# A change to a kernel

A Trainium2 kernel in raw Bass. Each change is traced through the code before it is run; then its result is given, and at the end why.

## The inputs

From the reference program:

~~~python
D_MODEL = 1024
BATCH = 1
SEQ = 256
DEPTH = 2
N_MEM = 256
N_EVEN = (DEPTH + 1) // 2
N_ODD = DEPTH // 2
EPS = 1e-6
ROPE_THETA = 10000.0
GLA_HEADS = 4
GLA_DK = D_MODEL // 16
GLA_DV = D_MODEL // 8
GLA_GATE_RANK = 16
GLA_TAU = 16.0
GLA_CHUNK = 64
SB_HEADS = 8
SB_DH = D_MODEL // 16
SB_Q_BLOCK = 128
MOBA_HEADS = 8
MOBA_DH = D_MODEL // 16
MOBA_BLOCK = 256
MOBA_TOPK = 3
MOBA_Q_BLOCK = 64
RG_WIDTH = D_MODEL // 2
RG_BLOCKS = 8
RG_BDIM = RG_WIDTH // RG_BLOCKS
RG_CONV = 4
RG_C = 8.0
XA_HEADS = 4
XA_DH = D_MODEL // 8
PEER_HEADS = 8
PEER_NKEYS = 128
PEER_N = PEER_NKEYS * PEER_NKEYS
PEER_DQ = D_MODEL // 4
PEER_TOPK = 16
PEER_T_BLOCK = 128
EVEN_WIDTHS = (GLA_HEADS * GLA_DK, GLA_HEADS * GLA_DK, GLA_HEADS * GLA_DV, GLA_HEADS * GLA_DV,
               GLA_GATE_RANK, SB_HEADS * SB_DH, SB_HEADS * SB_DH, SB_HEADS * SB_DH)
EVEN_IN = sum(EVEN_WIDTHS)
EVEN_OUT = GLA_HEADS * GLA_DV + SB_HEADS * SB_DH
ODD_IN = sum(ODD_WIDTHS)
~~~

The reference program's inputs, by name, type and shape:

~~~text
x: float32 [1, 256, 1024]
mem: float32 [1, 256, 1024]
positions: int32 [1, 256]
ev_norm: float32 [1, 1024]
ev_w_in: float32 [1, 1024, 3088]
ev_gla_gate_up: float32 [1, 16, 256]
ev_gla_gate_b: float32 [1, 256]
ev_gla_out_norm: float32 [1, 128]
ev_w_out: float32 [1, 1024, 1024]
od_norm: float32 [1, 1024]
od_w_in: float32 [1, 1024, 2560]
od_q_norm: float32 [1, 64]
od_k_norm: float32 [1, 64]
od_conv_w: float32 [1, 4, 512]
od_conv_b: float32 [1, 512]
od_gate_a_w: float32 [1, 8, 64, 64]
od_gate_a_b: float32 [1, 512]
od_gate_x_w: float32 [1, 8, 64, 64]
od_gate_x_b: float32 [1, 512]
od_lambda: float32 [1, 512]
od_w_out: float32 [1, 1024, 1024]
xa_norm: float32 [2, 1024]
xa_mem_norm: float32 [2, 1024]
xa_wq: float32 [2, 1024, 512]
xa_wkv: float32 [2, 1024, 1024]
xa_q_norm: float32 [2, 128]
xa_k_norm: float32 [2, 128]
xa_wo: float32 [2, 512, 1024]
ffn_norm: float32 [2, 1024]
peer_wq: float32 [2, 1024, 2048]
peer_subkeys: float32 [2, 8, 2, 128, 128]
peer_u: float32 [2, 16384, 1024]
peer_v: float32 [2, 16384, 1024]
~~~

## The kernel

This version passes the check below. Parts that the changes do not touch are left out, as marked.

~~~python
import math
from contextlib import ExitStack
import concourse.bass as bass
import numpy as np
from concourse import mybir
D = 1024
T = 256
M = 256
P = 128
KC = D // P
TT = T // P
LAYERS = 2
# ... lines 13 to 24 left out
PAIRS = PE_H * PE_K
EV = dict(gq=0, gk=256, gv=512, gr=1024, gg=1536, sq=1552, sk=2064, sv=2576)
# ... lines 27 to 32 stand in the diff
                  ("gate_b", 2), ("gla_out_norm", 1), ("mo_q_norm", 1), ("mo_k_norm", 1),
# ... lines 34 to 39 left out
CONSTS = {}
# ... lines 41 to 45 left out
SLOTS = 8
UNITS = PAIRS * TT
# ... lines 48 to 51 left out
FIRST_FROM = (-108, -4)
# ... lines 53 to 65 stand in the diff
    return len(EARLY_HEADS) + 1 + (l * UNITS + u - PAIRS) // PAIRS
def lists_ready(l, u):
    if l == 0 and u < PAIRS:
        return groups_routed(l, u)
    return len(EARLY_HEADS) + 1 + (l * UNITS + u - PAIRS) // 32
def level_pairs(t):
    r = list(level_range(t))
    return [r[i:i + 2] for i in range(0, len(r), 2)]
# ... lines 74 to 79 left out
def constants():
    c = np.zeros((P, NCONST), np.float32)
    def put(name, a):
        at, n = CONSTS[name]
# ... lines 84 to 89 left out
    for m in range(P):
        half = m % 64 // 32
# ... lines 92 to 103 left out
def weight_blocks(d):
# ... lines 105 to 119 left out
    for t in range(TT):
# ... lines 121 to 125 left out
def ring_places(blocks):
# ... lines 127 to 151 stand in the diff
    jobs = [(44, f"out{e}.0"), (48, f"out{e}.1"), (53, f"mean_xa{e}"), (56, f"xq{e}"), (61, f"xqn{e}"),
            (64, f"xs{e}.0"), (64, f"xs{e}.1"), (68, f"xt{e}.0"), (68, f"xt{e}.1"), (70, f"xm{e}"),
            (72, f"xo{e}.0"), (74, f"xo{e}.1"), (77, f"mean_ffn{e}"), (80, f"pq{e}.0")]
    if l == t == 0:
        jobs += [(82, f"pq{e}.h"), (83, f"ps{e}.0")]
    jobs += [(84, f"pq{e}.1"), (85, f"ps{e}.{'0' if l or t else 'h'}"), (85, f"xr{e}.0"), (88, f"pq{e}.2"), (89, f"ps{e}.1"),
             (89, f"xr{e}.1"), (92, f"pq{e}.3"), (93, f"ps{e}.2"), (97, f"ps{e}.3")]
    return jobs
# ... lines 160 to 187 left out
def trunk(nc, d, out_d):
# ... lines 189 to 192 left out
    BLOCKS = weight_blocks(d)
    AT = {name: b for b, (name, _, _) in enumerate(BLOCKS)}
    PLACE = ring_places(BLOCKS)
    with ExitStack() as ctx:
        def sb(name, shape, dt=F):
            return ctx.enter_context(nc.sbuf_tensor(name, shape, dt))
        def sem(name):
            return ctx.enter_context(nc.semaphore(name))
        xT = sb("xT", [P, KC, T])
        hT = sb("hT", [P, KC, T])
# ... lines 203 to 205 left out
        ring = sb("ring", [P, RING, BLOCK])
        arena = sb("arena", [P, 16384])
# ... lines 208 to 228 left out
        def const(name):
            at, n = CONSTS[name]
            return cst[:, at:at + n]
        def vec(name):
            at, n = VECS[name]
# ... lines 234 to 247 left out
        slot = [arena[:, j * 2 * D:(j + 1) * 2 * D] for j in range(SLOTS)]
        yrow = late[:, D:2 * D]
        dots = red[:, PAIRS:2 * PAIRS]
# ... lines 251 to 256 stand in the diff
        hh = heads_of(h_flat[:, 0:1024])
        mixh = heads_of(late[:, 0:1024])
        sqh, sqf = heads_of(sqb[:, 0:1024]), heads_of(h_flat[:, 1024:2048])
        FIRST = [(arena[:, 0:BLOCK], arena[:, BLOCK:2 * BLOCK]), (ring[:, 2, :], spare)]
        sqT = [heads_of(f[:, 1536:2048]) for f, _ in FIRST]
        skT = [heads_of(xrow[:, 1, 0:512]), heads_of(FIRST[1][0][:, 2048:2560])]
        sv = [xrow[:, 1, 512:1024], FIRST[1][0][:, 2560:3072]]
        gqk = [heads_of(f[:, 0:512]) for f, _ in FIRST]
        gv = [yrow[:, 0:512], FIRST[1][0][:, 512:1024]]
# ... lines 266 to 270 left out
        go, gsq, groot = [f[:, 2048:2560] for f, _ in FIRST], [f[:, 2560:3072] for f, _ in FIRST], [s[:, 0:512] for _, s in FIRST]
# ... lines 272 to 299 left out
        diag = level_flat.rearrange('p (n m) -> p n m', m=P)[:, 0:DIAGS, :]
# ... lines 301 to 307 stand in the diff
        masks_in = sem("masks_in")
# ... lines 309 to 328 left out
        half_sq, half_root, half_ready = ([sem(f"half_{what}_{at}") for at in ("mix", "xa", "ffn")]
# ... lines 330 to 341 left out
        gathered = [sem(f"gathered{j}") for j in range(SLOTS)]
# ... lines 343 to 347 left out
        stored = sem("stored")
        block = ctx.enter_context(nc.Block())
        def full(eng, name):
            b, n = JOB[name]
            eng.wait_ge(psum_full[b], n + 1)
            return psum[:, b, :]
        def bank_free(name):
            return psum_free[JOB[name][0]]
        def copied(eng, *names):
            for name in names:
                b, n = JOB[name]
                eng.wait_ge(psum_free[b], n + 1)
        def half(ap, t):
            return ap[:, :, t * P:(t + 1) * P]
# ... lines 362 to 365 left out
        KIND = {"ev": 0, "od": 0, "xa": 1, "ffn": 2}
# ... lines 367 to 374 left out
        def slot_of(u):
            return (u + 1) % SLOTS
        def landed(eng, l, u):
            eng.wait_ge(gathered[slot_of(u)], 16 * (l * UNITS // SLOTS + u // SLOTS + 1))
        def taken(eng, l, u):
            for r in range(2):
                eng.wait_ge(expert_mm[r], l * UNITS + u + 1)
        @block.sync
        def _(sp):
            at, _ = CONSTS["levels"]
            sp.dma_start(half(xT, 0), d["xT"][0]).then_inc(in_x, 16)
            sp.dma_start(cst[:, 0:2 * P], d["consts"][:, 0:2 * P]).then_inc(in_small, 16)
            sp.dma_start(vecs[:], d["vecs"]).then_inc(in_small, 16)
            def load(b):
                name, src, _ = BLOCKS[b]
                s, _, before = PLACE[b]
                if before is not None:
# ... lines 392 to 398 stand in the diff
            sp.dma_start(gate_up[:], d["gate_up"]).then_inc(in_gate, 16)
            load(1)
            sp.dma_start(cst[:, 2 * P:at], d["consts"][:, 2 * P:at]).then_inc(in_rest, 16)
            load(2)
            load(3)
            sp.dma_start(cst[:, at:NCONST], d["consts"][:, at:NCONST]).then_inc(in_mem, 16)
            sp.dma_start(memT[:], d["memT"]).then_inc(in_mem, 16)
            sp.dma_start(half(xT, 1), d["xT"][1]).then_inc(in_mem, 16)
            sp.dma_start(w_rg[:], d["rg_gates"]).then_inc(in_mem, 16)
            sp.dma_start(sinT[:].bitcast(I32), d["positions"].to_broadcast([P, T])).then_inc(in_mem, 16)
            for b in range(RING, len(BLOCKS)):
                load(b)
                if BLOCKS[b][0] == "out010":
                    full(sp, f"zr.1.{sb_rounds(1) - 1}")
                    sp.dma_start(masks[1], d["consts"][:, at:NCONST]).then_inc(masks_in, 16)
                for l in range(LAYERS):
                    for t in range(TT):
                        if BLOCKS[b][0] == f"pq{l}{t}0":
# ... lines 417 to 425 stand in the diff
            clock = [FIRST_FROM[0]]
            def until(g):
                while clock[0] <= g:
                    yield
# ... lines 430 to 435 left out
                return psum[:, b, :], psum_full[b]
# ... lines 437 to 448 stand in the diff
                                  const("swap") if b else ident)
                    last.then_inc(done, 1)
            def experts(l, t, fronts, previous=None):
# ... lines 452 to 457 stand in the diff
                        for r in range(2):
                            rows_in = slice(64 * r, 64 * r + 64)
                            col = 64 * (r ^ b)
                            last = mm(acc[b][0][col:col + 64], diag[rows_in, u % DIAGS, rows_in],
                                      v[rows_in, b * BANK:(b + 1) * BANK], k == 0, k == PAIRS - 1)
                            if b == 1:
# ... lines 464 to 472 stand in the diff
                    pe.sem_inc(done, 1)
            def column_means(name, l, t):
                kind = KIND[name]
                o, done = job(f"mean_{name}{l}{t}" if kind else f"mean_{name}.{t}")
                for c in range(KC):
                    if c % 4 == 0:
                        pe.wait_ge(half_sq[kind], 2 * (2 * l + t) + c // 4 + 1)
                    last = mm(o[:, 0:P], ones, (sqf if name == "ev" else sqh)[:, c, :], c == 0, c == KC - 1)
                last.then_inc(done, 1)
            def features4(name, block_name, width, col, src, nk, beats, norm=None, between=None):
                for j in range(4):
                    yield from until(beats[j])
                    if j == 0:
                        o, done = job(name)
                        w = weights(block_name, width)
                    for k in range(nk):
                        if norm and j == 0:
                            pe.wait_ge(half_ready[norm[0]], KC * norm[1] + k + 1)
                        last = mm(o[:, j * P:(j + 1) * P], w[:, k, col + j * P:col + (j + 1) * P], src[:, k, :],
                                  k == 0, k == nk - 1)
                    if j == 3:
                        last.then_inc(done, 1)
                    if between and j in between:
                        yield from between[j]()
            def rows4(name, block_name, first):
                for k in range(KC):
                    if k % 2 == 0:
                        yield from until(first + k // 2)
                    if k == 0:
                        o, done = job(name)
                        w = weights(block_name)
# ... lines 504 to 531 stand in the diff
                    return slice(c, c + P)
                def rows_of(h):
                    return slice(64 * (h % 2), 64 * (h % 2) + 64)
# ... lines 535 to 541 stand in the diff
                        for i, h in mine:
# ... lines 543 to 549 stand in the diff
                        rem = soft[p % 2]
# ... lines 551 to 558 left out
                    if p:
                        pe.wait_ge(sb_wt, sb_count(t, p - 1))
                        if p == 1:
                            copied(pe, f"sv.{t}")
                        o, done = job(f"so.{t}.{p - 1}")
                        for i, h in enumerate(sb_heads(t, p - 1)):
                            for kt in range(tiles):
                                last = mm(o[rows_of(h), i * P:(i + 1) * P], sv[kt][:, h * 64:(h + 1) * 64],
# ... lines 567 to 574 stand in the diff
                    last = mm(o[:, a * P:(a + 1) * P], gate_up[:, a * P:(a + 1) * P], ggT[t][0:GLA_RANK, :])
# ... lines 576 to 580 left out
                for j, levels in enumerate(level_pairs(t)):
# ... lines 582 to 598 left out
                for h in range(4):
                    a, par = h // 2, h % 2
# ... lines 601 to 609 left out
            def memory0():
# ... lines 611 to 614 left out
                mm(o[:, 0:T], ones, red[:]).then_inc(done, 1)
# ... lines 616 to 626 left out
                for i in range(2):
                    yield from until(g + 36)
# ... lines 629 to 635 stand in the diff
                            w = weights("xv0")
# ... lines 637 to 639 left out
            def memory1():
                at = MEMORY_FROM
# ... lines 642 to 668 left out
            def later(t):
                g = LATER_FROM[t]
                def beats(first):
                    return [g + first + j for j in range(4)]
# ... lines 673 to 743 left out
            def tail(l, t):
                g, q = tail_from(l, t), 2 * l + t
                e = f"{l}{t}"
                def beats(first, step=1):
                    return [g + first + j // (2 if step == 0 else 1) for j in range(4)]
# ... lines 749 to 759 left out
                yield from features4(f"xq{e}", f"xq{e}", 512, 0, hh, KC, beats(56), (KIND["xa"], q))
# ... lines 761 to 764 left out
                yield from until(g + 64)
# ... lines 766 to 772 stand in the diff
                        last = mm(o[:, i * M:(i + 1) * M], xqh[:, 2 * j + i, :], knT[:, 2 * j + i, :])
# ... lines 774 to 776 left out
                for j in range(2):
# ... lines 778 to 781 left out
                            last = nc.tensor.transpose(o[:, c:c + P], xph[:, 2 * j + i, m * P:(m + 1) * P], ident)
# ... lines 783 to 788 stand in the diff
                        last = mm(o[:, h * P:(h + 1) * P], vM[:, m, h * P:(h + 1) * P], xpth[:, h, m, :], m == 0, m == 1)
# ... lines 790 to 792 left out
                for b in range(2):
                    yield from features4(f"xo{e}.{b}", f"xo{e}", 1024, 512 * b, oh, XA_H, beats(72 + 2 * b, 0))
# ... lines 795 to 810 left out
                def first_heads():
                    w = weights(f"pq{e}0")
                    for i, part in enumerate(("0", "h")):
                        o, done = job(f"pq{e}.{part}")
                        for j in range(2):
                            for k in range(KC):
                                if i == j == 0:
                                    pe.wait_ge(half_ready[KIND["ffn"]], KC * q + k + 1)
# ... lines 819 to 859 left out
        def _(act):
            count = [0]
            clock = [FIRST_FROM[0]]
            def until(g):
                while clock[0] <= g:
                    yield
# ... lines 866 to 875 left out
            def copy_out(name, dst, scale=1.0):
# ... lines 877 to 882 left out
                fn(dst, o, ACT.Copy, scale=scale).then_inc(bank_free(name), 1)
            def squares(name, l, t, i):
                dst = (sqf if name == "ev" else sqh)[:, 4 * i:4 * i + 4, :]
                fn(dst, half(xT, t)[:, 4 * i:4 * i + 4, :], ACT.Square).then_inc(half_sq[KIND[name]], 1)
            def root(name, job_name):
                o = full(act, job_name)
                fn(rstdh[:], o[:, 0:P], ACT.Ln, scale=1.0 / D, bias=EPS).then_inc(bank_free(job_name), 1)
                copied(act, job_name)
                fn(rstdh[:], rstdh[:], ACT.Exp, scale=-0.5).then_inc(half_root[KIND[name]], 1)
# ... lines 892 to 902 left out
            def exponentials(first, n, of):
                act.wait_ge(top_ready, of + 1)
                fn(top[:, first:first + n, :], top[:, first:first + n, :], ACT.Exp).then_inc(top_exp, 1)
            def rows_out(l, t, before):
                if before:
                    full(act, f"back{before[0]}.{before[1]}.1")
                for b in range(2):
                    o = full(act, f"acc{l}.{t}.{b}")
                    fn(yrow[:, b * BANK:(b + 1) * BANK], o, ACT.Copy).then_inc(bank_free(f"acc{l}.{t}.{b}"), 1)
            def gates_ready(l, u):
                act.wait_ge(routed, groups_routed(l, u))
            def experts(l, t, fronts, closed):
# ... lines 915 to 925 stand in the diff
                    gates_ready(l, u)
                    fn(gains[:, r:r + 1], gelus[:, r:r + 1], ACT.Copy, scale=gateT[:, u:u + 1]).then_inc(gain_done, 1)
                    act.wait_ge(gain_done, l * UNITS + u + 1)
# ... lines 929 to 933 left out
                    clock[0] = l * UNITS + u + 1
# ... lines 935 to 941 stand in the diff
                    act.wait_ge(in_x, 16)
                squares("ev", 0, t, 0)
# ... lines 944 to 967 stand in the diff
                    if p:
                        full(act, f"so.{t}.{p - 1}")
                    fn(stick[:, 0:width], o[:, 0:width], ACT.Exp).then_inc(bank_free(f"zr.{t}.{p}"), 1)
                def soften(p):
                    o = full(act, f"zs.{t}.{p}")
                    a = soft[p % 2][:, 0:width]
                    if p >= 2:
                        full(act, f"zr.{t}.{p - 2}")
# ... lines 976 to 978 left out
                def mixed(p):
                    h = sb_heads(t, p)
                    r, n = slice(64 * (h[0] % 2), 64 * (h[0] % 2) + 64), len(h)
                    o = full(act, f"so.{t}.{p}")
# ... lines 983 to 989 stand in the diff
                        weigh(p - 1)
# ... lines 991 to 1000 stand in the diff
# ... lines 1001 to 1003 left out
                for i, m in enumerate(LEVELS):
# ... lines 1005 to 1013 left out
# ... lines 1014 to 1020 stand in the diff
                o = full(act, f"go.{t}")
                link(fn(go[t], o, ACT.Copy))
                fn(gsq[t], o, ACT.Square).then_inc(bank_free(f"go.{t}"), 1)
# ... lines 1024 to 1026 left out
                o = full(act, f"gn.{t}")
                fn(groot[t], o, ACT.Ln, scale=1.0 / GLA_DV, bias=EPS).then_inc(bank_free(f"gn.{t}"), 1)
                copied(act, f"gn.{t}")
                fn(groot[t], groot[t], ACT.Exp, scale=-0.5).then_inc(gla_root, 1)
            def memory0():
# ... lines 1032 to 1035 left out
                for q in range(4):
                    fn(sqb[:, 2 * q * T:(2 * q + 2) * T], flat(memT[:, 2 * q:2 * q + 2, :]), ACT.Square).then_inc(squared, 1)
# ... lines 1038 to 1043 left out
                fn(rstd[:], o[:, 0:T], ACT.Ln, scale=1.0 / D, bias=EPS).then_inc(bank_free("norm_mem"), 1)
# ... lines 1045 to 1056 left out
                act.wait_ge(tables, 1)
# ... lines 1058 to 1064 stand in the diff
                for i in range(2):
                    yield from until(at + 4 * i + 4)
                    copy_out(f"xk1.{i}", knT[:, 2 * i:2 * i + 2, :])
                    key_squares(1, i)
                yield from until(at + 10)
# ... lines 1070 to 1074 left out
            def later(t):
# ... lines 1076 to 1086 left out
                for i, name in enumerate(("mq", "mk")):
                    yield from until(g + 19 + 4 * i)
                    if i == 1:
                        act.wait_ge(lam_b, 1)
                        for j, gate in enumerate(("ga", "gx")):
# ... lines 1092 to 1095 left out
                            ins.then_inc(bank_free(f"{gate}.{t}"), 1)
# ... lines 1097 to 1139 left out
            def tail(l, t):
# ... lines 1141 to 1182 left out
                for n in range(4):
# ... lines 1184 to 1186 left out
                    else:
                        for i, part in enumerate(("0", "h")):
# ... lines 1189 to 1199 stand in the diff
            def laters():
                for t in range(TT):
                    yield from later(t)
            first = [mixer(0), breaking(0), gla(0), memory0(), tail(0, 0)]
            ahead = [mixer(1), breaking(1), gla(1), tail(0, 1), memory1(), laters()]
            for c in range(FIRST_FROM[0], 0):
                clock[0] = c + 1
# ... lines 1207 to 1215 left out
        def _(dve):
            V = nc.vector
            count = [0]
            clock = [FIRST_FROM[0]]
            def until(g):
                while clock[0] <= g:
                    yield
# ... lines 1223 to 1230 left out
            def normed(name, l, t):
                dve.wait_ge(half_root[KIND[name]], 2 * l + t + 1)
                gain = vec(f"{name}_norm" if KIND[name] == 0 else f"{name}_norm{l}")
                for c in range(KC):
                    V.scalar_tensor_tensor(hh[:, c, :], half(xT, t)[:, c, :], gain[:, c:c + 1], rstdh[:], ALU.mult, ALU.mult)\
                        .then_inc(half_ready[KIND[name]], 1)
# ... lines 1237 to 1247 left out
            def best_keys(l, t, first, n):
# ... lines 1249 to 1257 left out
                def src(h):
# ... lines 1259 to 1344 left out
            def softmax(t, first, n, of):
                dve.wait_ge(top_exp, of + 1)
                e, d_ = top[:, first:first + n, :], small[:, 48 + first:48 + first + n]
                link(V.tensor_reduce(d_, e, X, ALU.add))
                link(V.reciprocal(d_, d_))
                V.tensor_tensor(gateT[:, t * PAIRS + PE_K * first:t * PAIRS + PE_K * (first + n)]
                                .rearrange("p (h k) -> p h k", k=PE_K), e,
                                d_.rearrange("p (h o) -> p h o", o=1).to_broadcast([P, n, PE_K]), ALU.mult)\
                    .then_inc(routed, 1)
# ... lines 1354 to 1376 left out
            def route_early(first, heads, n):
                if n == 0:
                    best_keys(0, 0, 2 * first, 2 * heads)
                elif n == 1:
                    candidates(0, first, heads)
                    best_pairs(first, heads)
                elif n == 2:
                    ranks(first, heads)
                else:
                    chosen(0, 0, first, heads)
# ... lines 1387 to 1399 stand in the diff
                    for f in fronts:
                        next(f, None)
            def mixer(t):
                g = FIRST_FROM[t]
                yield from until(g + 6)
                if t == 0:
                    dve.wait_ge(in_small, 32)
# ... lines 1407 to 1413 stand in the diff
                    .to_broadcast([P, heads, width])
                def by_head(x):
                    return x[:, 0:heads * width].rearrange("p (h n) -> p h n", n=width)
                def remain(p):
                    o = full(dve, f"zs.{t}.{p}")
                    dve.wait_ge(sb_soft, sb_count(t, p))
                    a = by_head(soft[p % 2])
                    V.scalar_tensor_tensor(a, by_head(o), 0.0, a, ALU.max, ALU.add).then_inc(bank_free(f"zs.{t}.{p}"), 1)
                    copied(dve, f"zs.{t}.{p}")
                    V.scalar_tensor_tensor(a, a, -1.0, past, ALU.mult, ALU.mult).then_inc(sb_rem, 1)
                def mask(p):
                    copied(dve, f"zr.{t}.{p}")
# ... lines 1426 to 1432 stand in the diff
                        mask(p - 1)
# ... lines 1434 to 1440 stand in the diff
                    if i == 0:
                        copied(dve, f"qk.{t}")
# ... lines 1443 to 1454 left out
                def scores(j, levels):
                    for par in range(2):
                        name = f"lv.{t}.{j}.{par}"
                        o = full(dve, name)
                        for n, i in enumerate(levels):
                            s = heads_of(o[:, 2 * n * P:2 * (n + 1) * P])
                            if i == 0:
                                ins = V.tensor_copy(far[t][:, par], s)
                            else:
                                mask = masks[t][:, (i - 1) * P:i * P].bitcast(I32).rearrange("p (o q) -> p o q", o=1)\
                                    .to_broadcast([P, 2, P])
                                ins = V.copy_predicated(attn[t][:, par], mask, s)
                            if i != levels[-1]:
# ... lines 1468 to 1474 stand in the diff
                    .then_inc(bank_free(f"gate.{t}"), 1)
# ... lines 1476 to 1502 left out
                for j in range(len(todo) + 2):
                    if j < len(todo):
                        for n, i in enumerate(todo[j]):
                            yield from until(g + 31 + 2 * j + n)
                            if n == 0 and j:
                                full(dve, f"lv.{t}.{j - 1}.0")
                                full(dve, f"lv.{t}.{j - 1}.1")
# ... lines 1510 to 1513 left out
                        settle()
# ... lines 1515 to 1521 stand in the diff
                yield from until(g + 48)
                dve.wait_ge(gla_root, t + 1)
                link(V.scalar_tensor_tensor(go[t], go[t], vec("gla_out_norm"), groot[t], ALU.mult, ALU.mult))
                V.scalar_tensor_tensor(late[:, 0:512], go[t], 0.5, gden[t], ALU.mult, ALU.mult).then_inc(gla_out, 1)
            def rotary_angles():
                ang, kk, tmp = cosT[:], FIRST[0][1][:, 512:512 + T], FIRST[0][1][:, 768:768 + T]
# ... lines 1528 to 1541 left out
            def memory0():
# ... lines 1543 to 1548 left out
                sq = [sqb[:, c * T:(c + 1) * T] for c in range(KC)]
# ... lines 1550 to 1552 left out
                V.tensor_tensor(red[:], red[:], sq[KC - 1], ALU.add).then_inc(summed, 1)
# ... lines 1554 to 1575 left out
            def memory1():
                at = MEMORY_FROM
# ... lines 1578 to 1685 left out
            def tail(l, t):
# ... lines 1687 to 1713 left out
                for n in range(18 if q else 0):
                    yield from until(g + 87 + 2 * n)
                    route_late(l, t, n)
                    if n == 14:
                        softmax(t, 0, PE_H, len(EARLY_HEADS) + q - 1)
                if q == 0:
                    yield from until(g + 86)
# ... lines 1721 to 1726 stand in the diff
                    yield from later(t)
            first = [mixer(0), breaking(0), gla(0), memory0(), tail(0, 0)]
            ahead = [mixer(1), breaking(1), gla(1), tail(0, 1), memory1(), laters()]
            for c in range(FIRST_FROM[0], 0):
                clock[0] = c + 1
                for f in first + ahead:
                    next(f, None)
            closed = []
            for l in range(LAYERS):
                for t in range(TT):
# ... lines 1737 to 1739 left out
            copied(dve, "back1.1.0", "back1.1.1")
        @block.gpsimd
        def _(pool):
            for l in range(LAYERS):
# ... lines 1744 to 1749 stand in the diff
                                                 bass.IndirectOffsetOnAxis(ap=idxT[:, u:u + 1], axis=0))\
                        .then_inc(gathered[slot_of(u)], 16)
def kernel(**inputs):
    from concourse import bacc
    from concourse.bass_utils import run_bass_kernel_spmd
    a = {k: np.asarray(v) for k, v in inputs.items()}
    def columns(v, n=P):
        return np.ascontiguousarray(v.reshape(-1, n).T)
    def cols(w, at, n=512):
# ... lines 1759 to 1762 left out
    def put(name, v):
        at, n = VECS[name]
# ... lines 1765 to 1806 left out
    for l in range(LAYERS):
        arrays[f"xk{l}"], arrays[f"xv{l}"] = cols(a["xa_wkv"][l], 0), cols(a["xa_wkv"][l], 512)
# ... lines 1809 to 1811 left out
# ... lines 1812 to 1819 stand in the diff
~~~

## The check

Each version is built for the chip and then run in the instruction-level simulator with its race detector on. The run must end, and the outputs must be finite and agree with the reference within bounds. A version can fail by a data race, a semaphore race, a deadlock, NaN or inf, wrong values, a read of memory that it has not written, or a refusal by the build. The simulator fills memory that was never written with NaN and refuses most reads of bytes that still belong to an earlier tile. The race detector takes semaphore waits and drains, with what follows from them, as order. Queue order serves between TensorE's matmuls and transposes, except in the row-tile case below; on another engine it does not order a compute instruction's write after an earlier compute instruction's read, whatever the distance. It also counts as data races, when nothing orders them, two engines on one PSUM bank and 32-partition quadrant, reads included; two matmuls from different row tiles of one tiling mode into one bank and quadrant; and two Pool instructions in which different Q7 cores both read or both write the same 16 partitions, the cores being counted from each operand's start partition. A wait on an engine's compute instruction covers its earlier compute instructions. Most reads of SBUF or PSUM bytes last written under another tensor's name are refused, padding included.

## Change 1, to the kernel above

~~~diff
--- before.py
+++ after.py
@@ -27,6 +27,7 @@
 OD = dict(mq=0, mk=512, mv=1024, rx=1536, rg=2048)
 RING = 4
 BLOCK = 4096
+AHEAD_PLACES = dict(pq001=2, pq002=4, pq003=1)
 VECS = {}
 for _name, _n in (("ev_norm", KC), ("od_norm", KC), ("xa_norm0", KC), ("xa_norm1", KC),
                   ("xa_mem_norm0", KC), ("xa_mem_norm1", KC), ("ffn_norm0", KC), ("ffn_norm1", KC),
@@ -53,13 +54,19 @@
 NORM_AHEAD = (0, 9)
 MEMORY_FROM = 100
 LATER_FROM = (PAIRS, 2 * PAIRS)
-TAIL_LAG = 4
+TAIL_LAG = (4, 6)
+PLAN = (dict(sq=6, sk=8, a_unit=2, sv=10, qk=14, gg=18, gate=21, gv=20, gr=24, sb=12, gla=0, gv_out=26, gr_out=30),
+        dict(sq=6, sk=10, a_unit=1, sv=14, qk=18, gg=22, gate=25, gv=26, gr=32, sb=16, gla=2, gv_out=31, gr_out=37))
+ROUTE_AT = {1: (2, 0), 4: (2, 1), 7: (2, 2), 10: (2, 3), 13: (4, 0), 17: (6, 0), 21: (4, 1), 24: (6, 1), 44: (4, 2),
+            46: (4, 3), 48: (6, 2), 50: (6, 3)}
+GATES_AT = {9: 2, 46: 3, 50: 4}
+GATES_LAG = 3
 LATER_RING = 3
 FRONT_BANKS = 4
 MO_ORDER = (0, 2, 1, 3, 4, 6, 5, 7)
 EARLY_HEADS = ((0, 1), (1, 1), (2, 2), (4, 2), (6, 2))
 def tail_from(l, t):
-    return LATER_FROM[t] if l else FIRST_FROM[t] + TAIL_LAG
+    return LATER_FROM[t] if l else FIRST_FROM[t] + TAIL_LAG[t]
 def groups_routed(l, u):
     if l == 0 and u < PAIRS:
         return 1 + [first + n > u // PE_K for first, n in EARLY_HEADS].index(True)
@@ -127,25 +134,27 @@
     last, uses, places = {}, {}, []
     names = [name for name, _, _ in blocks]
     early, late = names.index("xq00"), names.index("od_rx0")
-    for b in range(len(blocks)):
+    for b, name in enumerate(names):
         s = b % RING if b < early else b % 2 if b < late else (b - late) % LATER_RING
+        s = AHEAD_PLACES.get(name, s)
         places.append((s, uses.get(s, 0), last.get(s)))
         uses[s] = uses.get(s, 0) + 1
         last[s] = b
     return places
 def first_jobs(t):
-    slots = [(6, 0, "sq"), (8, 0, "sk"), (10, 0, "sv"), (14, 0, "qk"), (18, 0, "gg"), (20, 0, "gv"),
-             (21, 2, "gate"), (24, 0, "gr")]
+    plan = PLAN[t]
+    slots = [(plan[n], 0, n) for n in ("sq", "sk", "sv", "qk", "gg", "gv")] + [(plan["gate"], 2, "gate"), (plan["gr"], 0, "gr")]
     slots = [(s, r, f"{n}.{t}") for s, r, n in slots]
     for p in range(sb_rounds(t)):
-        slots += [(12 + 4 * p, 1, f"zs.{t}.{p}"), (15 + 4 * p, 1, f"zr.{t}.{p}"), (19 + 4 * p, 1, f"so.{t}.{p}")]
-    slots += [(32 + 2 * j, 2, f"lv.{t}.{j}.{par}") for j in range(len(level_pairs(t))) for par in range(2)]
-    slots += [(43, 2, f"go.{t}"), (45, 2, f"gn.{t}")]
+        slots += [(plan["sb"] + at + 4 * p, 1, f"{n}.{t}.{p}") for at, n in ((0, "zs"), (3, "zr"), (7, "so"))]
+    g = plan["gla"]
+    slots += [(g + 32 + 2 * j, 2, f"lv.{t}.{j}.{par}") for j in range(len(level_pairs(t))) for par in range(2)]
+    slots += [(g + 43, 2, f"go.{t}"), (g + 45, 2, f"gn.{t}")]
     if t == 0:
         slots += [(24, 3, "norm_mem"), (28, 3, "xk0.0"), (30, 3, "xk0.1"), (36, 3, "xkn0.0"), (36, 3, "xkn0.1"), (42, 3, "xv0.0"),
                   (57, 3, "xv0.1")]
         slots += [(FIRST_FROM[n] - NORM_AHEAD[n] + 1 - FIRST_FROM[0], 5 * n, f"mean_ev.{n}") for n in range(TT)]
-    slots += [(s + TAIL_LAG, 4, n) for s, n in tail_jobs(0, t)]
+    slots += [(s + TAIL_LAG[t], 4, n) for s, n in tail_jobs(0, t)]
     return [n for _, _, n in sorted(slots, key=lambda x: x[:2])]
 def tail_jobs(l, t):
     e = f"{l}{t}"
@@ -251,6 +260,7 @@
         def heads_of(ap):
             return ap.rearrange("p (a t) -> p a t", t=P)
         spare = ring[:, LATER_RING, :]
+        places = [ring[:, s, :] for s in range(RING)] + [arena[:, 3 * BLOCK:4 * BLOCK]]
         mem_flat = memT[:].rearrange("p c t -> p (c t)")
         h_flat = hT[:].rearrange("p c t -> p (c t)")
         level_flat = const("levels")
@@ -301,7 +311,7 @@
         psum = ctx.enter_context(nc.psum_tensor("psum", [P, BANKS, BANK], F))
         psum_full = [sem(f"psum_full{b}") for b in range(BANKS)]
         psum_free = [sem(f"psum_free{b}") for b in range(BANKS)]
-        w_loaded = [sem(f"w_loaded{b}") for b in range(RING)]
+        w_loaded = [sem(f"w_loaded{b}") for b in range(RING + 1)]
         in_x, in_small = sem("in_x"), sem("in_small")
         in_gate = sem("in_gate")
         in_rest, in_mem = sem("in_rest"), sem("in_mem")
@@ -392,7 +402,7 @@
                     full(sp, BLOCKS[before][2])
                 if s == 2 and b > AT["xv1"]:
                     sp.wait_ge(k_norm, 4)
-                dst = ring[:, s, :].rearrange("p (k n) -> p k n", n=src.shape[2])
+                dst = places[s].rearrange("p (k n) -> p k n", n=src.shape[2])
                 sp.dma_start(dst, src).then_inc(w_loaded[s], 16)
             load(0)
             sp.dma_start(w_gg[:], d["ev_gg"]).then_inc(in_gate, 16)
@@ -417,9 +427,11 @@
                             full(sp, f"out{l}{t}.1")
                             sp.dma_start(sub_a, d["subkeys"][l][:, 0:1024]).then_inc(sub_loaded, 16)
                             sp.dma_start(sub_b, d["subkeys"][l][:, 1024:2048]).then_inc(sub_loaded, 16)
-            copied(sp, "back1.1.0", "back1.1.1")
-            sp.dma_start(out_d, xT[:]).then_inc(stored, 16)
-            sp.wait_ge(stored, 16)
+            for t in range(TT):
+                for b in range(2):
+                    copied(sp, f"back1.{t}.{b}")
+                    sp.dma_start(out_d[t, b], half(xT, t)[:, 4 * b:4 * b + 4, :]).then_inc(stored, 16)
+            sp.wait_ge(stored, 64)
         @block.tensor
         def _(pe):
             opened = [0] * BANKS
@@ -437,12 +449,12 @@
             def weights(name, shape3=None):
                 s, n, _ = PLACE[AT[name]]
                 pe.wait_ge(w_loaded[s], 16 * (n + 1))
-                return ring[:, s, :].rearrange("p (k n) -> p k n", n=shape3 or 512)
+                return places[s].rearrange("p (k n) -> p k n", n=shape3 or 512)
             def mm(out, lhsT, rhs, start=True, stop=True):
                 return nc.tensor.matmul(out, lhsT, rhs, start=start, stop=stop)
             def back(l, t):
-                copied(pe, f"acc{l}.{t}.0", f"acc{l}.{t}.1")
                 for b in range(2):
+                    copied(pe, f"acc{l}.{t}.{b}")
                     o, done = job(f"back{l}.{t}.{b}")
                     for c in range(4):
                         last = mm(o[:, c * P:(c + 1) * P], yrow[:, (4 * b + c) * P:(4 * b + c + 1) * P],
@@ -452,6 +464,10 @@
                 acc = [job(f"acc{l}.{t}.{b}") for b in range(2)]
                 for k in range(PAIRS):
                     u = t * PAIRS + k
+                    if u or l:
+                        clock[0] = l * UNITS + u + 1
+                        for f in fronts:
+                            next(f, None)
                     pe.wait_ge(weighed, l * UNITS + u + 1)
                     v = slot[slot_of(u)][:, D:2 * D]
                     for b in range(2):
@@ -464,9 +480,10 @@
                                 last.then_inc(expert_mm[r], 1)
                     if previous and k == BACK_LAG + 1:
                         back(*previous)
-                    clock[0] = l * UNITS + u + 1
-                    for f in fronts:
-                        next(f, None)
+                    if u == l == 0:
+                        clock[0] = 1
+                        for f in fronts:
+                            next(f, None)
                 for r in range(2):
                     pe.wait_ge(expert_mm[r], l * UNITS + (t + 1) * PAIRS)
                 for o, done in acc:
@@ -504,28 +521,28 @@
                     last = mm(o, hh[:, k, :], w[:, k, :], k == 0, k == KC - 1)
                 last.then_inc(done, 1)
             def mixer(t):
-                g = FIRST_FROM[t]
+                g, plan = FIRST_FROM[t], PLAN[t]
                 def beats(first, per_unit=1):
                     return [g + first + j // per_unit for j in range(4)]
                 yield from until(g - NORM_AHEAD[t] + 1)
                 if t == 0:
                     pe.wait_ge(in_small, 32)
                 column_means("ev", 0, t)
-                yield from features4(f"sq.{t}", f"ev_sq{t}", 512, 0, hh, KC, beats(6, 2), (KIND["ev"], t))
-                yield from features4(f"sk.{t}", f"ev_sk{t}", 512, 0, hh, KC, beats(8, 2))
-                yield from rows4(f"sv.{t}", f"ev_sv{t}", g + 10)
-                yield from features4(f"qk.{t}", f"ev_qk{t}", 512, 0, hh, KC, beats(14))
-                yield from until(g + 18)
+                yield from features4(f"sq.{t}", f"ev_sq{t}", 512, 0, hh, KC, beats(plan["sq"], plan["a_unit"]), (KIND["ev"], t))
+                yield from features4(f"sk.{t}", f"ev_sk{t}", 512, 0, hh, KC, beats(plan["sk"], plan["a_unit"]))
+                yield from rows4(f"sv.{t}", f"ev_sv{t}", g + plan["sv"])
+                yield from features4(f"qk.{t}", f"ev_qk{t}", 512, 0, hh, KC, beats(plan["qk"]))
+                yield from until(g + plan["gg"])
                 if t == 0:
                     pe.wait_ge(in_gate, 32)
                 o, done = job(f"gg.{t}")
                 for k in range(KC):
                     last = mm(o[0:GLA_RANK, 0:P], w_gg[:, k, :], hh[:, k, :], k == 0, k == KC - 1)
                 last.then_inc(done, 1)
-                yield from rows4(f"gv.{t}", f"ev_gv{t}", g + 20)
-                yield from features4(f"gr.{t}", f"ev_gr{t}", 512, 0, hh, KC, beats(24))
+                yield from rows4(f"gv.{t}", f"ev_gv{t}", g + plan["gv"])
+                yield from features4(f"gr.{t}", f"ev_gr{t}", 512, 0, hh, KC, beats(plan["gr"]))
             def breaking(t):
-                g = FIRST_FROM[t]
+                g = FIRST_FROM[t] + PLAN[t]["sb"]
                 tiles = t + 1
                 def columns_of(i, kt):
                     c = (i * tiles + kt) * P
@@ -535,7 +552,7 @@
                 for p in range(sb_rounds(t) + 1):
                     mine = list(enumerate(sb_heads(t, p)))
                     if p < sb_rounds(t):
-                        yield from until(g + 12 + 4 * p)
+                        yield from until(g + 4 * p)
                         if p == 0:
                             copied(pe, f"sq.{t}", f"sk.{t}")
                         o, done = job(f"zs.{t}.{p}")
@@ -543,7 +560,7 @@
                             for kt in range(tiles):
                                 last = mm(o[:, columns_of(i, kt)], skT[kt][rows_of(h), h // 2, :], sqT[t][rows_of(h), h // 2, :])
                         last.then_inc(done, 1)
-                    yield from until(g + 15 + 4 * p)
+                    yield from until(g + 3 + 4 * p)
                     if p < sb_rounds(t):
                         pe.wait_ge(sb_rem, sb_count(t, p))
                         o, done = job(f"zr.{t}.{p}")
@@ -567,8 +584,8 @@
                                           stick[:, columns_of(i, kt)], kt == 0, kt == t)
                         last.then_inc(done, 1)
             def gla(t):
-                g = FIRST_FROM[t]
-                yield from until(g + 21)
+                g = FIRST_FROM[t] + PLAN[t]["gla"]
+                yield from until(FIRST_FROM[t] + PLAN[t]["gate"])
                 copied(pe, f"gg.{t}")
                 o, done = job(f"gate.{t}")
                 for a in range(2):
@@ -629,7 +646,7 @@
                     pe.wait_ge(k_sq, i + 1)
                     o, done = job(f"xkn0.{i}")
                     mm(o, ones, key_tmp[0][:, 0, i * 512:(i + 1) * 512]).then_inc(done, 1)
-                for i, slots in ((0, (42, 43, 45, 47)), (1, (57, 57, 64, 65))):
+                for i, slots in ((0, (42, 43, 45, 47)), (1, (57, 57, 66, 70))):
                     for k in range(KC):
                         yield from until(g + slots[k // 2])
                         if k == 0:
@@ -766,7 +783,6 @@
                 pe.wait_ge(xq_norm, q + 1)
                 if t == 0:
                     pe.wait_ge(k_norm, 2 * l + 2)
-                    copied(pe, f"xv{l}.0", f"xv{l}.1")
                 for j in range(2):
                     o, done = job(f"xs{e}.{j}")
                     for i in range(2):
@@ -783,6 +799,8 @@
                     last.then_inc(done, 1)
                 yield from until(g + 70)
                 copied(pe, f"xt{e}.0", f"xt{e}.1")
+                if t == 0:
+                    copied(pe, f"xv{l}.0", f"xv{l}.1")
                 o, done = job(f"xm{e}")
                 for h in range(XA_H):
                     for m in range(2):
@@ -915,11 +933,8 @@
                 for k in range(PAIRS):
                     u = t * PAIRS + k
                     r = u % SLOTS
-                    if l == t == 0 and k == 0:
-                        exponentials(0, 1, 0)
-                        exponentials(1, 1, 1)
-                    if l == t == 0 and k % 8 == 0 and 0 < k < 32:
-                        exponentials(k // 4, 2, k // 8 + 1)
+                    if l == t == 0 and k in GATES_AT:
+                        exponentials(*EARLY_HEADS[GATES_AT[k]], GATES_AT[k])
                     act.wait_ge(dotted, l * UNITS + u + 1)
                     fn(gelus[:, r:r + 1], dots[:, k:k + 1], ACT.Gelu).then_inc(gelu_done, 1)
                     act.wait_ge(gelu_done, l * UNITS + u + 1)
@@ -935,7 +950,7 @@
                     for f in fronts:
                         next(f, None)
             def mixer(t):
-                g = FIRST_FROM[t]
+                g, plan = FIRST_FROM[t], PLAN[t]
                 yield from until(g - NORM_AHEAD[t])
                 if t == 0:
                     load_table(EXP_LN_SET)
@@ -944,24 +959,24 @@
                 squares("ev", 0, t, 1)
                 yield from until(g - NORM_AHEAD[t] + 2)
                 root("ev", f"mean_ev.{t}")
-                yield from until(g + 8)
+                yield from until(g + plan["sk"] + plan["a_unit"] % 2)
                 copy_out(f"sq.{t}", sqT[t], SB_D ** -0.5)
-                yield from until(g + 11)
+                yield from until(g + plan["sv"] + 1)
                 copy_out(f"sk.{t}", skT[t])
-                yield from until(g + 15)
+                yield from until(g + plan["sv"] + 5)
                 copy_out(f"sv.{t}", sv[t])
-                yield from until(g + 19)
+                yield from until(g + plan["qk"] + 5)
                 o = full(act, f"qk.{t}")
                 fn(gqk[t][:, 0:2, :], heads_of(o[:, 0:256]), ACT.Copy, scale=GLA_DK ** -0.5)
                 fn(gqk[t][:, 2:4, :], heads_of(o[:, 256:512]), ACT.Copy).then_inc(bank_free(f"qk.{t}"), 1)
-                yield from until(g + 20)
+                yield from until(g + plan["gg"] + 2)
                 copy_out(f"gg.{t}", ggT[t][0:GLA_RANK, :])
-                yield from until(g + 26)
+                yield from until(g + plan["gv_out"])
                 copy_out(f"gv.{t}", gv[t])
-                yield from until(g + 30)
+                yield from until(g + plan["gr_out"])
                 copy_out(f"gr.{t}", grT[t])
             def breaking(t):
-                g = FIRST_FROM[t]
+                g = FIRST_FROM[t] + PLAN[t]["sb"]
                 width = SB_H // sb_rounds(t) * (t + 1) * P
                 def weigh(p):
                     o = full(act, f"zr.{t}.{p}")
@@ -983,7 +998,7 @@
                     fn(mixh[r, 4 + h[0] // 2:4 + h[0] // 2 + n, :], heads_of(o[r, 0:n * P]), ACT.Copy)\
                         .then_inc(bank_free(f"so.{t}.{p}"), 1)
                 for p in range(sb_rounds(t) + 1):
-                    yield from until(g + 14 + 4 * p)
+                    yield from until(g + 2 + 4 * p)
                     if t:
                         load_table(EXP_LN_SET)
                     if p:
@@ -991,10 +1006,10 @@
                     if p < sb_rounds(t):
                         soften(p)
                     if p:
-                        yield from until(g + 17 + 4 * p)
+                        yield from until(g + 5 + 4 * p)
                         mixed(p - 1)
             def gla(t):
-                g = FIRST_FROM[t]
+                g = FIRST_FROM[t] + PLAN[t]["gla"]
                 yield from until(g + 26)
                 copied(act, f"gate.{t}")
                 link(fn(gl[t], gy[t], ACT.Abs))
@@ -1014,7 +1029,7 @@
                     e = e.rearrange("p a (n m) -> p (a n) m", m=2 * m)
                     fn(e[:, :, m:], e[:, :, m:], ACT.Exp, scale=1.0 / GLA_TAU).then_inc(decay_ready, 1)
                     fn(e[:, :, :m], e[:, :, :m], ACT.Exp, scale=-1.0 / GLA_TAU).then_inc(decay_ready, 1)
-                yield from until(g + 34)
+                yield from until(g + 34 + PLAN[t]["gla"])
                 copied(act, f"gr.{t}")
                 fn(gden[t], grT[t], ACT.Tanh, scale=0.5).then_inc(gla_gate, 1)
                 yield from until(g + 45)
@@ -1058,7 +1073,7 @@
                 fn(sinT[:], sinT[:], ACT.Sin).then_inc(tables, 1)
                 fn(cosT[:], cosT[:], ACT.Sin).then_inc(tables, 1)
                 load_table(EXP_LN_SET)
-                yield from until(g + 66)
+                yield from until(g + 72)
                 copy_out("xv0.1", vM[:, 1, :])
             def memory1():
                 at = MEMORY_FROM
@@ -1189,11 +1204,15 @@
                             o = full(act, f"pq{e}.{part}")
                             fn(qph[:, 0, 2 * i:2 * i + 2, :], heads_of(o[:, 2 * i * P:2 * (i + 1) * P]), ACT.Copy)\
                                 .then_inc(bank_free(f"pq{e}.{part}"), 1)
+                    if q == 0 and n == 1:
+                        exponentials(0, 1, 0)
                     yield from until(g + 86 + 4 * n)
                     if n in (1, 2):
                         copy_out(f"xr{e}.{n - 1}", xrow[:, t, (n - 1) * BANK:n * BANK])
                     if q or n:
                         copy_out(f"ps{e}.{n}", lateh[:, n * BANK:(n + 1) * BANK])
+                    if q == 0 and n == 1:
+                        exponentials(1, 1, 1)
                 if q:
                     yield from until(g + 115)
                     exponentials(0, PE_H, len(EARLY_HEADS) + q - 1)
@@ -1387,13 +1406,11 @@
             def experts(l, t, fronts, closed):
                 for k in range(PAIRS):
                     unit(l, t * PAIRS + k)
-                    if l == t == 0 and k == 1:
-                        softmax(0, 0, 1, 0)
-                        softmax(0, 1, 1, 1)
-                    if l == t == 0 and k % 8 == 1 and 1 < k < 32:
-                        softmax(0, k // 8 * 2, 2, k // 8 + 1)
-                    if l == t == 0 and k % 2 == 1 and k < 24:
-                        route_early(2 + k // 8 * 2, 2, k % 8 // 2)
+                    if l == t == 0 and k - GATES_LAG in GATES_AT:
+                        of = GATES_AT[k - GATES_LAG]
+                        softmax(0, *EARLY_HEADS[of], of)
+                    if l == t == 0 and k in ROUTE_AT:
+                        route_early(ROUTE_AT[k][0], 2, ROUTE_AT[k][1])
                     if closed and k == BACK_LAG + 4:
                         add_back(*closed[-1])
                     clock[0] = l * UNITS + t * PAIRS + k + 1
@@ -1407,7 +1424,7 @@
                     dve.wait_ge(in_x, 16)
                 normed("ev", 0, t)
             def breaking(t):
-                g = FIRST_FROM[t]
+                g = FIRST_FROM[t] + PLAN[t]["sb"]
                 heads = SB_H // sb_rounds(t)
                 width = (t + 1) * P
                 past = (const("past")[:, P:3 * P] if t else const("past")[:, 0:P]).rearrange("p (o n) -> p o n", o=1)\
@@ -1426,7 +1443,7 @@
                     w = by_head(stick)
                     V.scalar_tensor_tensor(w, w, 1.0, past, ALU.min, ALU.mult).then_inc(sb_wt, 1)
                 for p in range(sb_rounds(t) + 1):
-                    yield from until(g + 15 + 4 * p)
+                    yield from until(g + 3 + 4 * p)
                     if p == t == 0:
                         dve.wait_ge(in_rest, 16)
                     if p:
@@ -1434,7 +1451,7 @@
                     if p < sb_rounds(t):
                         remain(p)
             def gla(t):
-                g = FIRST_FROM[t]
+                g = FIRST_FROM[t] + PLAN[t]["gla"]
                 def operands(i):
                     m = LEVELS[i]
                     dve.wait_ge(decay_ready, decay_count(t, i))
@@ -1468,7 +1485,7 @@
                                 link(ins)
                         ins.then_inc(bank_free(name), 1)
                         copied(dve, name)
-                yield from until(g + 23)
+                yield from until(FIRST_FROM[t] + PLAN[t]["gate"] + 2)
                 o = full(dve, f"gate.{t}")
                 step(V.tensor_scalar(gy[t][:, 0, :], o[:, 0:P], vec("gate_b")[:, 0:1], None, ALU.add))
                 V.tensor_scalar(gy[t][:, 1, :], o[:, P:2 * P], vec("gate_b")[:, 1:2], None, ALU.add)\
@@ -1515,7 +1532,7 @@
                     if j >= 1 and j - 1 < len(todo):
                         yield from until(g + 33 + 2 * j)
                         scores(j - 1, todo[j - 1])
-                    if j == 2:
+                    if j == (4 if t else 2):
                         dve.wait_ge(gla_gate, t + 1)
                         step(V.scalar_tensor_tensor(gden[t], gden[t], 1.0, grT[t], ALU.add, ALU.mult))
                 dve.sem_inc(scores_in, 1)
@@ -1721,6 +1738,8 @@
                     for head in range(2):
                         for n in range(4):
                             route_early(head, 1, n)
+                    for head in range(2):
+                        softmax(0, head, 1, head)
                     copied(dve, "xr00.0", "xr00.1")
             def laters():
                 for t in range(TT):
@@ -1744,6 +1763,8 @@
                 for u in range(UNITS):
                     if u % PE_K == 0:
                         pool.wait_ge(idx_ready, lists_ready(l, u))
+                    if l == 0 and slot_of(u) == 3 * SLOTS // 4 and u < SLOTS:
+                        full(pool, "pq00.2")
                     if l or u >= SLOTS:
                         taken(pool, l, u - SLOTS)
                     nc.gpsimd.indirect_dma_start(slot[slot_of(u)], None, d["experts"],
@@ -1812,8 +1833,8 @@
     nc = bacc.Bacc("TRN2", target_bir_lowering=False, num_devices=1)
     d = {n: nc.dram_tensor(f"in_{n}", x.shape, mybir.dt.from_np(x.dtype), kind="ExternalInput").ap()
          for n, x in arrays.items()}
-    out_d = nc.dram_tensor("out_0", (P, KC, T), mybir.dt.float32, kind="ExternalOutput").ap()
+    out_d = nc.dram_tensor("out_0", (TT, 2, P, 4, P), mybir.dt.float32, kind="ExternalOutput").ap()
     trunk(nc, d, out_d)
     r = run_bass_kernel_spmd(nc, [{f"in_{n}": x for n, x in arrays.items()}], core_ids=[0])
     y = r.results[0]["out_0"]
-    return np.ascontiguousarray(y.transpose(1, 0, 2).reshape(D, T).T).reshape(1, T, D)
+    return np.ascontiguousarray(y.transpose(0, 4, 1, 3, 2)).reshape(1, T, D)
~~~

### Trace

1. Hunks in order.
- `AHEAD_PLACES`: pq001 to place 2, pq002 to place 4, pq003 to place 1.
- `TAIL_LAG`, `PLAN`: beats per half, t=0 keeps its old beats, t=1 moves later; `ROUTE_AT`, `GATES_AT`: the units of layer 0, t=0 at which routing and exponentials run.
- `ring_places`, `first_jobs`: place override; job order, hence PSUM banks.
- `places`, `w_loaded`: fifth place, arena columns 12288 to 16383, with its own semaphore.
- SP: output as four DMAs, `stored` to 64.
- PE: `back` waits per half; fronts tick before the unit instead of after; xv0.1 spread to beats 66 and 70; the `copied(xv)` wait moves from xs to xm.
- ACT: exponentials move to the tail and to units 9, 46, 50; xv0.1 copied at 72.
- DVE: softmax and routing beats, `gden` at j=4 for t=1.
- Pool: a wait on pq00.2 before slot 6.
- Host: output shape and transpose.

2. Place 4. Slot j is `arena[:, j * 2 * D:(j + 1) * 2 * D]`, so 12288 to 16383 is slots 6 and 7. With `slot_of(u) = (u + 1) % SLOTS`, u=0 takes slot 1, u=4 slot 5, u=5 slot 6, u=6 slot 7, u=7 slot 0. The new condition `slot_of(u) == 3 * SLOTS // 4 and u < SLOTS` holds for u=5 only. Pool then waits `full(pool, "pq00.2")`, whose increment rides on the last matmul that reads pq002. Slot 7 is gathered after slot 6's wait, on the same queue. u=13 goes through `taken`. Does Pool's wait hold up pq00.2? That job stands at 88 + 4 - 108 = -16 and needs no gather.

3. First writer of those bytes: the load of pq002, with no `before`, then `pe.wait_ge(w_loaded[4], 16)`. One load uses the semaphore. The printed arena views of the first half (`FIRST[0]`) end at 8192. Views in lines 266 to 299 are left out, so an early tenant of 12288 upward cannot be excluded, but none is printed.

4. Place 2 for pq001. It overlaps `FIRST[1][0]`, where sqT[1], skT[1], sv[1], gqk[1] live. ACT first writes there with `copy_out("sq.1")` at -4 + 11 = 7. pq00.1 is read at -104 + 84 = -20, and ACT itself copies pq00.1 out before 7, so it has already waited for that bank. Ordered. The `if s == 2 and b > AT["xv1"]` wait on `k_norm` 4 would strand SP if pq001 followed xv1. Layer 1's keys belong to `MEMORY_FROM = 100`, far after -20; the block order itself is left out. The old holder of place 2 is awaited through `before`.

5. PE ticks ahead of the unit. At u=c-1 PE may now wait, in a front, for ACT or DVE at tick c, which they reach after their own unit c-1. Do those units need PE unit c-1? Gather needs `expert_mm` eight units back; `diag` is indexed `u % DIAGS`, so reuse is DIAGS units back. With two or more, no cycle. For u=0 the old order stays. `zr.1.p` at sb+3 waits for DVE's `remain` at sb+3, fed by ACT's `soften` at sb+2: it flows.

6. t=1 beats. sq 6 to 9, copied 11; sk 10 to 13, copied 15; zs.1.0 at 16 waits for both. sv 14 to 17, copied 19. qk 18 to 21, copied 23. gg 22, copied 24; gate 25; DVE 27; ACT 28. gr 32 to 35, copied 37, tanh at 38, DVE's j=4 at 2 + 33 + 8 = 43. Should PE need gr's bank at lv.1.1 (36), it waits for ACT at 37, and nothing printed for ACT between needs that job. No cycle.

7. xv0.1 is the sharper question. It is opened at 57, its last matmuls are at 70, and ACT frees it at 72. Jobs after it in the sorted list: mean_xa00 (57), xq00 (60), xqn00 (65), xs00.0 (68), xs00.1 (68), xt (72). If the first phase rotated over only four banks, xs00.0 would reuse xv0.1's bank at 68, before the matmuls of 70, and PE would block itself. With eight banks the eighth successor is xm00 (74): mean, xq, xqn, xs, xs, xt, xt, xm. That comes after the copy at 72. The assignment of `JOB` is left out. `BANKS` and `FRONT_BANKS = 4` both exist, and before unit 0 no accumulator is open, but the printed lines do not settle it.

8. The moved wait. `copied(pe, "xv0.0", "xv0.1")` now precedes xm, the first reader of vM; xs reads only xqh and knT. PE reaches it at 74, after issuing 70; ACT needs nothing from xm before 72. For l=1 the move is equally sound, as xs10 reads no vM. The weights of xv0 stay in place until their job.

9. Early exponentials. In ACT's tail, n=1, `exponentials(0, 1, 0)` waits `top_ready` 1 from DVE's route_early at g+86. That needs ps00.0, which rests on pq00.0, copied at n=0, ahead on ACT. `exponentials(1, 1, 1)` waits for head 1, and DVE's loop over heads runs before its softmax waits. DVE's `copied(xr00.0, xr00.1)` comes after, fed by ACT n=1 and 2. No circle.

10. Late groups. Routing (2,·) at 1, 4, 7, 10; exponential at 9, softmax at 12; gate needed at u=32. (4,·) at 13, 21, 44, 46; exponential 46, softmax 49; needed at 64, lists at about 56. (6,·) at 17, 24, 48, 50; exponential 50, softmax 53; needed at 96. `idx_ready` rises in group order 10, 46, 50. Every ranks stage precedes its exponential by two units. Groups 4 and 6 now interleave: do they share scratch? `top` is indexed by head; the other buffers are left out. best_keys(6) stays at 17.

11. Output. `out_d[t, b]` is [P, 4, P], as is `half(xT, t)[:, 4 * b:4 * b + 4, :]`. Four DMAs give 64, and only the full count is awaited, which the Trainium skill's DMA page requires. The transpose (0, 4, 1, 3, 2) gives half, token, b, c, partition, so feature (4b+c)·128+p. Right. `back` with b=0 reads only yrow's first 512 columns, covered by `acc.0`'s copy.

12. Weighing. No certain fault follows from printed lines. The riskiest new access is the gather into slots 6 and 7 over pq002, closed by `full(pool, "pq00.2")`. The main open hazard is xs00.0 meeting xv0.1's bank, which would be a deadlock on every schedule if the rotation were four; next comes scratch shared by the interleaved groups. The forecast is a pass, with a hang as the likeliest failure.

Verdict before the run: it passes the check (chance of passing: 66 in 100).

### Result

The version failed with a data race.

~~~text
RaceCondition: Single-core race (core 0)
WRITE(hT) without proper synchronization with prior op READ(hT) which is PE instruction #596, but this WRITE is only synchronized with PE instructions through #575.
Prior Instruction I-940 :  PE Matmult out=[dt.float32@psum_set+3456:[[4096, 128], [1, 128]]] in=[dt.float32@hT_set:[[2048, 128], [1, 128]], dt.float32@ring_set+4480:[[16384, 128], [1, 128]]] start_tensor_calc=True stop_tensor_calc=False tile_size=(128, 128) tile_position=(0, 0) 
Current Instruction I-11314 : DVE TensorScalarPtr wait:S[half_root_mix]>=2 out=[dt.float32@hT_set:[[2048, 128], [1, 128]]] in=[dt.float32@xT_set+128:[[2048, 128], [1, 128]], dt.float32@vecs_set:[[105, 128], [1, 1]], dt.float32@rstdh_set:[[128, 128], [1, 128]]] op0=AluOpType.mult reverse0=False op1=AluOpType.mult reverse1=False apply_transpose=False is_tensor_scalar_addr=False is_scalar_tensor_tensor=True is_tensor_tensor_scan=False negate_second_output=False  update:S[half_ready_mix]++1
~~~

## Trying a fix

DVE's write of hT behind `half_root_mix>=2` is `normed("ev", 0, 1)`. PE #596 reads hT chunk 0 with ring offset 4480, which is place 1, column 384, and writes bank 6, column 384: `j == 3`, `k == 0`, likely of pq00.3 at beat -9. `mean_ev.1` stands at -12, so `half_root` reaches only the earlier PE work, #575. Formerly `softmax(0, 0, 1, 0)` at unit 1 waited for exponentials that ACT issued at unit 0, after its copy of ps00.3. The change moved `exponentials(0, 1, 0)` and `exponentials(1, 1, 1)` into the tail at `n == 1`, before that copy. A repair must make DVE wait for pq00.3's last matmul before it overwrites `hh`. Waiting at the write keeps the early exponentials. Later norms follow their hT readers through their own column means.

~~~diff
--- before.py
+++ after.py
@@ -1423,4 +1423,6 @@
                     dve.wait_ge(in_small, 32)
                     dve.wait_ge(in_x, 16)
+                if t:
+                    full(dve, "pq00.3")
                 normed("ev", 0, t)
             def breaking(t):
~~~

The last matmul of pq00.3 carries the bank's full increment, so the wait covers all of its reads of hT. PE issues that job before unit 0 and needs nothing from DVE's tick at beat 2, so no circle arises. Later increments of the bank's semaphore come from PE in order. What remains is whether the first race hid another: scratch shared by the interleaved routing groups, or left-out accesses that relied on the old exponential wait. A pass is more likely than not. Chance of passing: 77 in 100.

The patched version passed the check.

The run confirms that waiting for pq00.3 cures this race; the patched version was not run on a chip. The wait adds only the missing order and keeps the early exponentials. The beat of pq00.3's matmuls and the claim about later norms rest partly on left-out lines.

## Why change 1 failed

The rule comes from the message and the check: a write on one engine needs a semaphore path from another engine's earlier read of the same bytes. Before the change that path was incidental, a by-product of the softmax waits at unit 1. The Trainium skill's big-picture page calls unsynchronised access by parallel engines a real hazard. A PE stall after `mean_ev.1` could let DVE overwrite unread operands on a chip; not run.

The trace in hindsight. Step 9 fell short. It tested the moved exponentials and softmaxes only for cycles and ended "No circle." It never listed the order that the deleted `softmax(0, 0, 1, 0)` and `softmax(0, 1, 1, 1)` at k == 1 had given DVE. No step visited `normed("ev", 0, t)` for t=1 or the last readers of `hh`, though its only printed wait is `dve.wait_ge(half_root[KIND[name]], 2 * l + t + 1)`.

Step 4 followed place 2 and left pq003's place 1 untraced. Step 7's feared hang is no fault: the patched version keeps those lines and ran to its end. The message's stride of 4096 shows that `psum` has eight banks of 512, but not how the jobs rotate over them. Its count of eight successors, ending at xm00 (74), holds. Step 12 ranked that hang as the likeliest failure and named no race over `hh`.

To carry over. When a change removes an engine's semaphore wait or moves it to an earlier producer, list everything the old wait had ordered behind it. Then find that engine's later overwrites of shared buffers and, for each, check that its remaining waits still cover the buffer's last reader.
